# A change to a kernel

A Trainium2 kernel in Tile for eight cores. Each change is traced through the code before it is run; then its result is given, and at the end why.

## The inputs

From the reference program:

~~~python
D_MODEL = 1024
BATCH = 1
SEQ = 1024
DEPTH = 2
N_MEM = 256
A_HEADS = 4
A_QK_DIM = 64
A_V_DIM = 2 * A_QK_DIM
A_QK_COLS = A_HEADS * 2 * A_QK_DIM
A_WIDTH = A_HEADS * A_V_DIM
POOL_WINDOWS = (2, 4, 8, 16)
POOL_GROUPS = len(POOL_WINDOWS)
POOL_GROUP_DIM = (D_MODEL // 2) // POOL_GROUPS
POOL_WIDTH = POOL_GROUPS * POOL_GROUP_DIM
EVEN_IN = 2 * A_QK_COLS + A_WIDTH + POOL_WIDTH
EVEN_MIX = A_WIDTH + POOL_WIDTH
CONV_WIDTH = 3
CONV_DIM = D_MODEL
X_HEADS = 4
X_HEAD_DIM = D_MODEL // X_HEADS
D_FF = 4 * D_MODEL
REL_BUCKETS = 32
REL_MAX_EXACT = REL_BUCKETS // 2
REL_MAX_DIST = 128
Q_BLOCK = 128
N_EVEN = (DEPTH + 1) // 2
N_ODD = DEPTH // 2
EPS = 1e-6
kernel_name = "hybrid_diffattn_pool_shortconv_trunk"
_drawn_inputs = setup_float32
def setup_float32(seed: int = 0) -> dict:
    key = jax.random.key(0)
    ks = iter(jax.random.split(key, 32))
    f32 = jnp.float32
    def nrm(shape, scale):
        return jax.random.normal(next(ks), shape, f32) * scale
    def gain(shape):
        return 1.0 + nrm(shape, 0.02)
    return {
        "x": nrm((BATCH, SEQ, D_MODEL), 1.0),
        "mem": nrm((BATCH, N_MEM, D_MODEL), 1.0),
        "rel_bias": nrm((REL_BUCKETS, A_HEADS), 0.5),
        "mem_norm_g": gain((D_MODEL,)),
        "norm_mix_g": gain((DEPTH, D_MODEL)),
        "norm_xattn_g": gain((DEPTH, D_MODEL)),
        "norm_mlp_g": gain((DEPTH, D_MODEL)),
        "final_norm_g": gain((D_MODEL,)),
        "ab_w_in": nrm((N_EVEN, D_MODEL, EVEN_IN), D_MODEL ** -0.5),
        "ab_w_out": nrm((N_EVEN, EVEN_MIX, D_MODEL), EVEN_MIX ** -0.5),
        "lambda_q1": nrm((N_EVEN, A_QK_DIM), 0.1),
        "lambda_k1": nrm((N_EVEN, A_QK_DIM), 0.1),
        "lambda_q2": nrm((N_EVEN, A_QK_DIM), 0.1),
        "lambda_k2": nrm((N_EVEN, A_QK_DIM), 0.1),
        "subln_g": gain((N_EVEN, A_V_DIM)),
        "pool_w": nrm((N_EVEN, POOL_GROUPS, POOL_GROUP_DIM, POOL_GROUP_DIM), POOL_GROUP_DIM ** -0.5),
        "pool_scale": 1.0 + nrm((N_EVEN, POOL_WIDTH), 0.1),
        "conv_w_in": nrm((N_ODD, D_MODEL, 3 * CONV_DIM), D_MODEL ** -0.5),
        "conv_w": nrm((N_ODD, CONV_WIDTH, CONV_DIM), CONV_WIDTH ** -0.5),
        "conv_w_out": nrm((N_ODD, CONV_DIM, D_MODEL), CONV_DIM ** -0.5),
        "xattn_wq": nrm((DEPTH, D_MODEL, D_MODEL), D_MODEL ** -0.5),
        "xattn_wkv": nrm((DEPTH, D_MODEL, 2 * D_MODEL), D_MODEL ** -0.5),
        "xattn_wo": nrm((DEPTH, D_MODEL, D_MODEL), D_MODEL ** -0.5),
        "mlp_w1": nrm((DEPTH, D_MODEL, D_FF), D_MODEL ** -0.5),
        "mlp_w2": nrm((DEPTH, D_FF, D_MODEL), D_FF ** -0.5),
    }
def setup_float32(seed=0):
    import zlib
    import numpy as np
    out = dict(_drawn_inputs(seed))
    spreads = {}
    factors = {'mem_norm_g': 8.0,
     'norm_xattn_g': 8.0,
     'final_norm_g': 8.275,
     'lambda_q1': 8.0,
     'subln_g': 4.846,
     'norm_mlp_g': 2.817}
    for name, (base, spread) in spreads.items():
        noise = np.random.default_rng([zlib.crc32(name.encode()), seed]).standard_normal(out[name].shape)
        drawn = base * np.exp(spread * noise) if base else spread * noise
        out[name] = __import__('jax').numpy.asarray(drawn.astype(out[name].dtype))
    for name, factor in factors.items():
        out[name] = (out[name] * factor).astype(out[name].dtype)
    return out
def setup_inputs():
    return {k: jnp.asarray(v).astype(jnp.bfloat16) for k, v in setup_float32(0).items()}
~~~

## The kernel

This version passes the check below. Parts that the changes do not touch are left out, as marked.

~~~python
import math
import ml_dtypes
import numpy as np
import concourse.bass as bass
from concourse import mybir
from concourse.replica_groups import get_cc_xor_peer_info
BF = mybir.dt.bfloat16
FP = mybir.dt.float16
F32 = mybir.dt.float32
FR = mybir.dt.float32r
ACT = mybir.ActivationFunctionType
ALU = mybir.AluOpType
AX = mybir.AxisListType
G8 = [list(range(8))]
EPS = 1e-6
NEG = -1.0e30
def input_shard_spec():
    return {
        "mlp_w1": (None, None, "hbm"),
        "mlp_w2": (None, "hbm", None),
        "conv_w": (None, None, "hbm"),
        "conv_w_out": (None, "hbm", None),
        "mem": (None, "hbm", None),
        "xattn_wq": (None, None, ("core_a", "core_b")),
        "xattn_wo": (None, ("core_a", "core_b"), None),
    }
def _bucket(n):
    if n < 16:
        return n
    v = np.float32(np.log(np.float32(n) / np.float32(16))) / np.float32(math.log(8.0)) * np.float32(16)
    return min(16 + int(v), 31)
def _bias_table():
    e = np.zeros((33, 384), np.float32)
    for i in range(384):
        d = 255 - i
        if d < 0:
            e[32, i] = 1.0
        else:
            e[_bucket(d), i] += 8.0
            e[31, i] -= 8.0
    return e.astype(ml_dtypes.bfloat16)
def _bands():
    b = np.zeros((4, 128, 3, 128), np.float32)
    for g, w in enumerate((2, 4, 8, 16)):
        for t in range(128):
            for s in range(max(0, t - w + 1), t + 1):
                b[g, s, 0, t] = 1.0 / w
                b[g, s, 2, t] = 1.0 / min(t + 1, w)
            for s in range(t - w + 1, 0):
                b[g, s + 128, 1, t] = 1.0 / w
            b[g, t, 0, t] -= 1.0
            b[g, t, 2, t] -= 1.0
    return b.reshape(4, 128, 384).astype(np.float16)
def kernel(tc, ins, outs):
# ... lines 55 to 57 left out
    with ExitStack() as ctx:
        cp = ctx.enter_context(tc.tile_pool(name="const", bufs=1))
        ring = ctx.enter_context(tc.tile_pool(name="ring", bufs=6))
        wk = ctx.enter_context(tc.tile_pool(name="work", bufs=2))
        big = ctx.enter_context(tc.tile_pool(name="big", bufs=1))
        psB = ctx.enter_context(tc.tile_pool(name="psB", bufs=2, space=bass.MemoryType.PSUM))
        psT = ctx.enter_context(tc.tile_pool(name="psT", bufs=2, space=bass.MemoryType.PSUM))
        psA_ = tc.tile_pool(name="psA", bufs=2, space=bass.MemoryType.PSUM)
        psA = psA_.__enter__()
        dp = ctx.enter_context(tc.tile_pool(name="dr", bufs=1, space=bass.MemoryType.DRAM))
        SP, POOL = mybir.EngineType.SP, mybir.EngineType.Pool
        ctx.enter_context(tc.manual_schedule(engines={SP, POOL}))
        def after(inst, dep):
            tc.add_manual_dep(
                inst.ins,
                dep.ins.name,
                mybir.DependencyInfo(mybir.DependencyClass.Sync, mybir.DependencyReason.DATA),
                reason="DMA queue order",
            )
        def to_pair(cc, sem, dst, src):
            for arm in tc.SwitchCoreId([POOL]):
                p = get_cc_xor_peer_info(arm.logical, 1, node_id_4=arm.node_id_4)
                q = get_cc_xor_peer_info(arm.logical ^ 1, 1, node_id_4=arm.node_id_4)
                cc.remote_dma(dst, src, remote_sem=sem, pid=p.peer_pid, routing_id=p.peer_routing_id, dma_engine_mask=p.peer_dma_mask)
                cc.wait_inc(sem, bin(q.peer_dma_mask).count("1"), acquire=[dst])
        def to_first(cc, dst, src):
            for arm in tc.SwitchCoreId([POOL]):
                rank = arm.logical % 8
                first = arm.logical - rank
                if rank:
                    p = get_cc_xor_peer_info(arm.logical, rank, node_id_4=arm.node_id_4)
                    cc.remote_dma(dst[:, rank, :], src, remote_sem=cc.sems[rank // 4], pid=p.peer_pid, routing_id=p.peer_routing_id, dma_engine_mask=p.peer_dma_mask)
                else:
                    cc.wait_entry_barrier(synchronizes=[dst[:, 1:8, :]])
                    for z, ranks in enumerate((range(1, 4), range(4, 8))):
                        masks = [get_cc_xor_peer_info(first + r, r, node_id_4=arm.node_id_4).peer_dma_mask for r in ranks]
                        cc.wait_inc(cc.sems[z], sum(bin(m).count("1") for m in masks), acquire=[dst[:, ranks.start : ranks.stop, :]])
        def pa():
            return psA.tile([128, 1024], F32, tag="A", name="pA")
        def pair():
            return [psC.tile([128, 512], F32, tag="C", name="pC") for _ in range(2)]
        def pb():
            return psB.tile([128, 512], F32, tag="B", name="pB")
        def pt(dt=FP):
            return psT.tile([128, 1024], dt, tag="T", name="pT")
# ... lines 103 to 105 left out
        wz = cp.tile([128, 512], BF, name="wz")
        nc.vector.memset(wz[:], 0.0)
        def warm(ps, n):
            for _ in range(n):
                nc.tensor.matmul(ps[:, 0:512], lhsT=wz[:, 0:128], rhs=wz[:], start=True, stop=True)
        rows1 = cp.tile([16, 128], BF, name="rows1")
        rows2 = cp.tile([128, 128], BF, name="rows2")
        nc.vector.memset(rows2[:], 0.0)
        ident = cp.tile([128, 128], BF, name="ident_s")
        nc.sync.dma_start(out=ident[:], in_=ident_d[:, :])
        nc.sync.dma_start(out=rows1[0:16, :], in_=ins["norm_mix_g"].rearrange("l (k p) -> (l k) p", p=128))
        xs4 = big.tile([128, 4, 1024], BF, tag="sr", name="xs4")
        xts = [wk.tile([128, 1024], BF, tag="xt", name=f"xt{t}", bufs=4)[:] for t in range(4)] + [xs4[:, t, :] for t in range(4)]
        def xload(t):
            nc.sync.dma_start(out=xts[t], in_=ins["x"][0, t * 128 : (t + 1) * 128, :])
# ... lines 121 to 124 left out
        relc = cp.tile([32, 1], BF, name="relc")
        nc.gpsimd.dma_start(out=relc[:], in_=ins["rel_bias"][:, bass.ds(head, 1)])
        ebias = cp.tile([33, 384], BF, name="ebias_s")
# ... lines 128 to 139 left out
        band = cp.tile([128, 384], FP, name="band")
        nc.gpsimd.dma_start(out=band[:], in_=band_d[bass.ds(head, 1), :, :].rearrange("o p n -> (o p) n"))
        poolw = cp.tile([64, 128], BF, name="poolw")
        nc.gpsimd.dma_start(out=poolw[:], in_=ins["pool_w"][0].rearrange("g c d -> (g c) d")[bass.ds(pid * 64, 64), :])
        w_in = ins["ab_w_in"][0].rearrange("(k p) n -> p k n", p=128)
        LO = slice(64, 320)
        wr = big.tile([128, 8, 320], BF, tag="t3", name="wr")
        whi = big.tile([128, 8, 320], FP, tag="t6", name="whi")
        wlo = big.tile([128, 8, 256], BF, tag="e4a", name="wlo")
# ... lines 149 to 159 left out
            def part(i):
                if i == 0:
                    nc.sync.dma_start(out=wq3, in_=ins["xattn_wq"][l].rearrange("(k p) n -> p k n", p=128))
                elif i == 1:
                    nc.sync.dma_start(out=wk3[:, :, 0:256], in_=wkv[:, :, bass.ds(head * 256, 256)])
                elif i == 2:
                    nc.sync.dma_start(out=wk3[:, :, 256:512], in_=wkv[:, :, bass.ds(head * 256 + 1024, 256)])
                else:
                    nc.sync.dma_start(out=wo3, in_=ins["xattn_wo"][l].rearrange("(k p) n -> p k n", p=128))
            return part, wq3, wk3, wo3
        identh = cp.tile([128, 128], FP, name="identh")
        nc.vector.tensor_copy(identh[:], ident[:])
        identr = cp.tile([128, 128], FR, name="identr")
        nc.vector.tensor_copy(identr[:], ident[:])
        identf = cp.tile([128, 128], F32, name="identf")
        nc.vector.tensor_copy(identf[:], ident[:])
        onesf = cp.tile([128, 128], F32, name="onesf")
        nc.vector.memset(onesf[:], 1.0)
        epst = cp.tile([128, 1], F32, name="epst")
        nc.vector.memset(epst[:], EPS)
        nc.scalar.preload_act_table_set("natural_log_exp_and_others")
        def rsqrt(dst, src):
            nc.scalar.activation(dst, src, ACT.Ln, bias=epst[:])
            nc.scalar.activation(dst, dst, ACT.Exp, scale=-0.5)
        gT1 = cp.tile([128, 16], F32, name="gT1")
        gT = cp.tile([128, 128], F32, name="gT")
        def gcol(r, n=8):
            src = gT1 if r < 16 else gT
            return src[:, r : r + n].unsqueeze(2).to_broadcast([128, n, 128])
        def table_g_t(wqT, wq3, d):
            ps = pt(BF)
            for k in range(8):
                nc.tensor.transpose(ps[:, k * 128 : (k + 1) * 128], wq3[:, k, d * 128 : (d + 1) * 128], ident[:])
            nc.vector.tensor_copy(wqT[:, d, :], ps[:])
        def table_g_a(l, wq3):
            wqT = wk.tile([128, 2, 1024], FP, tag="wqT", name="wqT", bufs=1)
            for d in range(2):
                table_g_t(wqT, wq3, d)
            return [wqT]
        def table_g_k(l, wk3, g):
# ... lines 200 to 207 left out
            kT_ = wk.tile([128, 2, 2, 128], FP, tag="kvT", name="kT_")
# ... lines 209 to 213 left out
        def table_g_b(l, g):
            wqT, kT_ = g
            gg = wk.tile([128, 1024], FP if l else FR, tag="xt" if l else "gg", name="gg", bufs=4 if l else 1)
            nz = 2 if l == 0 else 1
            for c in range(2):
                gps = pb()
                for k in range(4):
                    for d in range(2):
                        for z in range(nz):
                            nc.tensor.matmul(
                                gps[:, k * 128 : (k + 1) * 128],
                                lhsT=wqT[:, d, (4 * c + k) * 128 : (4 * c + k + 1) * 128],
                                rhs=kT_[:, z, d, :],
                                start=(d == 0 and z == 0),
                                stop=(d == 1 and z == nz - 1),
                            )
                nc.vector.tensor_tensor(
                    out=gg[:, c * 512 : (c + 1) * 512].rearrange("p (k t) -> p k t", k=4),
                    in0=gps[:].rearrange("p (k t) -> p k t", k=4),
                    in1=gcol(16 + 8 * l + 4 * c, 4),
                    op=ALU.mult,
                )
            return gg
        def table_v(l, wk3, vps=None):
            vps = vps or pb()
            for d in range(2):
                for k in range(8):
                    nc.tensor.matmul(vps[:, d * 128 : (d + 1) * 128], lhsT=wk3[:, k, 256 + d * 128 : 384 + d * 128], rhs=memT[:, k, :], start=(k == 0), stop=(k == 7))
            vT_ = wk.tile([128, 2, 2, 128], FP, tag="kvT", name="vT_")[:, 0]
            nc.scalar.copy(vT_, vps[:, 0:256].rearrange("p (d t) -> p d t", d=2))
            return vT_
        def table_u(l, vT_, wo3):
            gu = wk.tile([128, 1024], FP, tag="gu", name="gu")
            for c in range(2):
                ups = pb()
                for d in range(2):
                    nc.tensor.matmul(ups[:], lhsT=vT_[:, d, :], rhs=wo3[:, d, c * 512 : (c + 1) * 512], start=(d == 0), stop=(d == 1))
                nc.scalar.copy(gu[:, c * 512 : (c + 1) * 512], ups[:])
            return gu
        h = big.tile([128, 1024], F32, name="h")
        def small(name):
            return wk.tile([128, 1], F32, tag=name, name=name, bufs=2)[:]
        def scaled(name, a, mul):
            t = small(name)
            nc.vector.tensor_scalar(out=t, in0=a, scalar1=mul, scalar2=None, op0=ALU.mult)
            return t
        def prescale(q, src=None):
            hs = wk.tile([128, 1024], F32, tag="msr", name="hs", bufs=1)
            nc.vector.tensor_scalar(out=hs[:], in0=h[:] if src is None else src, scalar1=q, scalar2=None, op0=ALU.mult)
            return hs
        def gather(dst, src, stream, dep=None):
            with tc.collective(replica_groups=G8, shared_outs=[dst], sems=1, stream=stream) as cc:
                if dep is not None:
                    after(nc.gpsimd.nop(), dep)
                inc = cc.remote_dma_broadcast_einops(dst, src[:], remote_sem=cc.sems[0], repeat="R p f -> S p R f")
                sent = nc.gpsimd.nop()
                cc.wait_inc(cc.sems[0], inc, acquire=[dst])
            return sent
        qkT = big.tile([128, 2, 1024], FR, tag="qr", name="qkT")
        qT = qkT[0:64, 0, :]
        kT = qkT[0:64, 1, :]
        vaug = big.tile([128, 8, 130], FP, tag="e4b", name="vaug")
        uu = big.tile([128, 8, 64], FP, name="uu")
        nc.vector.tensor_copy(vaug[:, :, 128:130], onesf[:, 0:16].rearrange("p (a b) -> p a b", b=2))
        memT = big.tile([128, 8, 128], FP, name="memT")
        meml = wk.tile([128, 8, 128], FP, tag="hTp", name="meml", bufs=1)
        PE, ACTE, DVE = mybir.EngineType.PE, mybir.EngineType.Activation, mybir.EngineType.DVE
        ctx.enter_context(tc.manual_schedule(engines={PE, ACTE, DVE}))
        xTs, r2s = {}, {}
        def xpose(c):
            xT = xTs[c] = ring.tile([128, 8, 256], BF, tag="w", name="xT")
            for s in range(2):
                ps = pt(BF)
                for k in range(8):
                    nc.tensor.transpose(ps[:, k * 128 : (k + 1) * 128], xts[2 * c + s][:, k * 128 : (k + 1) * 128], ident[:])
                nc.vector.tensor_copy(xT[:, :, s * 128 : (s + 1) * 128], ps[:].rearrange("p (k t) -> p k t", k=8))
        def square(src, acc):
            junk = wk.tile([128, 1024], BF, tag="junk", name="junk", bufs=1)
            return nc.scalar.activation(junk[:], src, ACT.Square, scale=1.0 / 32, accum_out=acc)
        def stats(c):
            ss2 = wk.tile([128, 2], F32, tag="ss2", name="ss2")
            square(xts[2 * c], ss2[:, 0:1])
            sq = square(xts[2 * c + 1], ss2[:, 1:2])
            r2s[c] = wk.tile([128, 2], F32, tag="r2", name="r2", bufs=4)
            rsqrt(r2s[c][:], ss2[:])
            return sq
        def vu_mm(c, vps, z):
            for s in range(2):
                for k in range(8):
                    n = (0, 64)[z]
                    nc.tensor.matmul(vps[s][:, n:192], lhsT=xTs[c][:, k, s * 128 : (s + 1) * 128], rhs=(whi[:, k, 0:192], wlo[:, k, 0:128])[z], start=(z == 0 and k == 0), stop=(z == 1 and k == 7))
        def vu_out(c, vps, ss=range(2)):
            for s in ss:
                t = 2 * c + s
                nc.scalar.activation(vaug[:, t, 0:128], vps[s][:, 64:192], ACT.Copy, scale=r2s[c][:, s : s + 1])
                nc.scalar.activation(uu[:, t, :], vps[s][:, 0:64], ACT.Copy, scale=r2s[c][:, s : s + 1])
        def qk_mm(c, qk, z):
            for k in range(8):
                nc.tensor.matmul(qk[:, 0:256], lhsT=(whi[:, k, 192:320], wlo[:, k, 128:256])[z], rhs=xTs[c][:, k, :], start=(z == 0 and k == 0), stop=(z == 1 and k == 7))
        def qk_out(c, qk):
            for s in range(2):
                nc.tensor.matmul(qk[:, 512 + s * 128 : 640 + s * 128], lhsT=r2s[c][:, s : s + 1].to_broadcast([128, 128]), rhs=identf[:], start=True, stop=True)
            rB = wk.tile([128, 256], F32, tag="zr", name="rB")
            nc.scalar.copy(rB[:], qk[:, 512:768])
            cs = slice(c * 256, (c + 1) * 256)
            nc.vector.tensor_tensor(out=qT[:, cs], in0=qk[0:64, 0:256], in1=rB[0:64, :], op=ALU.mult)
            nc.vector.tensor_tensor(out=kT[:, cs], in0=qk[64:128, 0:256], in1=rB[64:128, :], op=ALU.mult)
        def proj(c):
            vps = [pb(), pb()]
            vu_mm(c, vps, 0)
            vu_mm(c, vps, 1)
            vu_out(c, vps)
        def proj2(c):
            qk = pa()
            qk_mm(c, qk, 0)
            qk_mm(c, qk, 1)
            qk_out(c, qk)
        def scores(i):
# ... lines 332 to 342 left out
            mx = wk.tile([128, 1], F32, tag="mx", name="mx")
            nc.vector.tensor_reduce(out=mx[:], in_=sps[:, 0:nk], axis=AX.X, op=ALU.max)
            nm = wk.tile([128, 1], F32, tag="nm", name="nm")
            nc.vector.tensor_scalar(out=nm[:], in0=mx[:], scalar1=-0.125, scalar2=None, op0=ALU.mult)
            return sps, nm
        def expo(i, sps, nm):
            nk = (i + 1) * 128
            pr = wk.tile([128, 1024], FP, tag="xt", name="PR", bufs=4)
            nc.scalar.activation(pr[:, 0:nk], sps[:, 0:nk], ACT.Exp, bias=nm[:], scale=0.125)
            return pr
        def flip(i, pr):
# ... lines 354 to 357 left out
            pT_ = wk.tile([128, 1024], FP, tag="PT", name="PT")
# ... lines 359 to 366 left out
        snd_ = big.tile([128, 8, 192], F32, tag="t3", name="snd")
        snd, sndy = snd_[:, :, 0:128], snd_[:, :, 128:192].bitcast(FP)
        def values(i, pT_):
            ops = pb()
            for j in range(i + 1):
                nc.tensor.matmul(ops[:, 0:130], lhsT=pT_[:, j * 128 : (j + 1) * 128], rhs=vaug[:, j, :], start=(j == 0), stop=(j == i))
            rl = wk.tile([128, 1], F32, tag="rl", name="rl")
            nc.vector.reciprocal(rl[:], ops[:, 128:129])
            return nc.vector.tensor_scalar(out=snd[:, i, :], in0=ops[:, 0:128], scalar1=rl[:], scalar2=None, op0=ALU.mult)
        ptb = big.tile([64, 1024], FP, tag="on", name="ptb")
        def pool_a():
            pps = pa()
            for t in range(8):
                ts_ = slice(t * 128, (t + 1) * 128)
                bm = band[:, 256:384] if t == 0 else band[:, 0:128]
                nc.tensor.matmul(pps[0:64, ts_], lhsT=uu[:, t, :], rhs=bm, start=True, stop=(t == 0))
                if t:
                    nc.tensor.matmul(pps[0:64, ts_], lhsT=uu[:, t - 1, :], rhs=band[:, 128:256], start=False, stop=True)
            nc.scalar.copy(ptb[:, 0:512], pps[0:64, 0:512])
            nc.vector.tensor_copy(ptb[:, 512:1024], pps[0:64, 512:1024])
        def pool_b():
            yps = pa()
            for c in range(2):
                nc.tensor.matmul(yps[:, c * 512 : (c + 1) * 512], lhsT=poolw[:], rhs=ptb[:, c * 512 : (c + 1) * 512], start=True, stop=True)
            y3 = yps[:].rearrange("p (s t) -> p s t", s=8)
            nc.scalar.activation(sndy, y3, ACT.Copy, scale=gT[:, 81:82])
        def load_half(ap, c, name):
            w = ring.tile([128, 4096], BF, tag="w", name=name)
            w3 = w[:].rearrange("p (k n) -> p k n", k=4)
            return w3, nc.sync.dma_start(out=w3, in_=ap[c * 512 : (c + 1) * 512, :].rearrange("(k p) n -> p k n", p=128))
        def load_cols(ap, c0, name):
            w = ring.tile([128, 4096], BF, tag="w", name=name)
            w3 = w[:].rearrange("p (k n) -> p k n", k=8)
            return w3, nc.sync.dma_start(out=w3, in_=ap.rearrange("(k p) n -> p k n", p=128)[:, :, c0 : c0 + 512])
# ... lines 401 to 406 left out
        for cols in (slice(0, 192), slice(192, 320)):
# ... lines 408 to 410 left out
            nc.vector.tensor_tensor(out=whi[:, 0:4, cols], in0=wr[:, 0:4, cols], in1=gT1[:, 0:4].unsqueeze(2).to_broadcast([128, 4, n]), op=ALU.mult)
        def low(ks):
            for k in ks:
                nc.vector.scalar_tensor_tensor(out=wlo[:, k], in0=wr[:, k, LO], scalar=gT1[:, k : k + 1], in1=whi[:, k, LO], op0=ALU.mult, op1=ALU.subtract)
        vps0 = [pb(), pb()]
        vu_mm(0, vps0, 0)
        relb = cp.tile([33, 128], BF, name="relb")
        nc.vector.memset(relb[:], NEG)
        relf = cp.tile([32, 1], F32, name="relf")
# ... lines 420 to 424 left out
        bvec = cp.tile([128, 2, 384], BF, name="bvec")
        nc.vector.tensor_copy(bvec[:, 0, :], bps[:, 0:384])
        nc.vector.tensor_tensor(out=bvec[:, 1, :], in0=bps[:, 0:384], in1=bvec[:, 0, :], op=ALU.subtract)
        bdr = dp.tile([2, 128, 384], BF, name="bdr")
        nc.gpsimd.dma_start(out=bdr[:].rearrange("z p n -> p z n"), in_=bvec[:])
        biasT = cp.tile([128, 2, 256], BF, name="biasT")
# ... lines 431 to 434 left out
        mt = wk.tile([128, 1024], BF, tag="gu", name="mt")
        nc.sync.dma_start(out=mt[:], in_=ins["mem"][0])
        tw0_ = big.tile([128, 2, 4096], BF, tag="allu", name="tw0_")
# ... lines 438 to 453 left out
        def score(i):
            prs[i] = expo(i, *scores(i))
        def turn(i):
            pts[i] = flip(i, prs[i])
# ... lines 458 to 460 left out
        ssm = wk.tile([128, 1], F32, tag="ss", name="ssm", bufs=4)
        square(mt[:], ssm[:])
        rm = wk.tile([128, 1], F32, tag="rm", name="rm")
        rsqrt(rm[:], ssm[:])
        proj2(1)
        ms = wk.tile([128, 1024], FR, tag="msr", name="ms", bufs=1)
# ... lines 467 to 474 left out
        lamp = cp.tile([128, 2], F32, name="lamp")
        nc.vector.tensor_tensor(out=lamp[:], in0=gT[:, 82:84], in1=gT[:, 84:86], op=ALU.mult)
        mf = wk.tile([128, 8, 128], F32, tag="msr", name="mf", bufs=1)
        g0 = [wk.tile([128, 2, 1024], FP, tag="wqT", name="wqT0", bufs=1)]
        def mem_T(c):
            mps = pb()
            b = slice(4 * c, 4 * c + 4)
            for k in range(4 * c, 4 * c + 4):
                nc.tensor.matmul(mps[:, (k - 4 * c) * 128 : (k - 4 * c + 1) * 128], lhsT=ms[:, k * 128 : (k + 1) * 128], rhs=identr[:], start=True, stop=True)
            nc.vector.tensor_tensor(out=mf[:, b], in0=mps[:].rearrange("p (k t) -> p k t", k=4), in1=gcol(48 + 4 * c, 4), op=ALU.mult)
            nc.scalar.copy(memT[:, b], mf[:, b])
# ... lines 486 to 502 left out
        allg = big.tile([128, 8, 1024], FR, tag="allg", name="allg")
# ... lines 504 to 510 left out
        lame = cp.tile([128, 2], F32, name="lame")
        nc.scalar.activation(lame[:], lps[:, 0:2], ACT.Exp)
        neglam = cp.tile([128, 1], F32, name="neglam")
# ... lines 514 to 537 left out
        xo = big.tile([128, 1024], BF, tag="t2", name="xo")
# ... lines 539 to 541 left out
        tw1 = table_weights(1, ring.tile([128, 4096], BF, tag="w", name="wqo"), ring.tile([128, 4096], BF, tag="w", name="wkk")[:])
# ... lines 543 to 545 left out
        g1 = [wk.tile([128, 2, 1024], FP, tag="wqT", name="wqT1", bufs=1)]
# ... lines 547 to 550 left out
        psC = ctx.enter_context(tc.tile_pool(name="psC", bufs=4, space=bass.MemoryType.PSUM))
        rcv = big.tile([128, 8, 192], F32, tag="qr", name="rcv")
# ... lines 553 to 555 left out
        allu = big.tile([128, 8, 1024], FP, tag="allu", name="allu")
        gather(allu[:], gu0, "ag")
        dconv = big.tile([128, 12, 128], FP, tag="t6", name="dconv")
        for i in range(12):
            nc.gpsimd.tensor_scalar(out=dconv[:, i, :], in0=ident[:], scalar1=gT[:, 56 + i : 57 + i], scalar2=None, op0=ALU.mult)
        mixT = wk.tile([128, 8, 128], FP, tag="hT", name="mixT")
        r4 = rcv[:, :, 0:128].rearrange("p (h m) f -> p h m f", m=2)
        ry4 = rcv[:, :, 128:192].bitcast(FP).rearrange("p (h m) f -> p h m f", m=2)
        od = wk.tile([128, 4, 128], F32, tag="zr", name="od")
# ... lines 565 to 569 left out
        osq = wk.tile([128, 4, 128], F32, tag="zr", name="osq")
        oss = big.tile([128, 4], F32, name="oss")
# ... lines 572 to 574 left out
        ps = pair()
        def mix_mm(ks, start, stop):
            for c in range(2):
                for k in ks:
                    nc.tensor.matmul(ps[c][:], lhsT=mixT[:, k, :], rhs=(wob, woa)[k // 4][:, k % 4, c * 512 : (c + 1) * 512], start=(start and k == ks[0]), stop=(stop and k == ks[-1]))
        mix_mm((4, 5, 6, 7), True, False)
        on = big.tile([128, 4, 128], FR, tag="on", name="on")
        nc.vector.tensor_tensor(out=on[:], in0=od[:], in1=oss[:].unsqueeze(2).to_broadcast([128, 4, 128]), op=ALU.mult)
        ops_ = pb()
        for k in range(4):
            nc.tensor.matmul(ops_[:, k * 128 : (k + 1) * 128], lhsT=on[:, k, :], rhs=identr[:], start=True, stop=True)
        nc.vector.tensor_scalar(
            out=mixT[:, 0:4, :], in0=ops_[:, 0:512].rearrange("p (k t) -> p k t", k=4), scalar1=gT[:, 80:81], scalar2=0.8, op0=ALU.mult, op1=ALU.mult
        )
        table_g_t(g1[0], tw1[1], 1)
        mix_mm((0, 1, 2, 3), False, True)
        table_g_k(1, tw1[2], g1)
        def next_T(make_hb, grow, fr=False):
            hb = wk.tile([128, 1024], FR if fr else FP, tag="msr" if fr else "xt", name="hb", bufs=1 if fr else 4)
            hT = wk.tile([128, 8, 128], FR if fr else FP, tag="gg" if fr else "hT", name="hT", bufs=1 if fr else 2)
            tps = []
            ss = wk.tile([128, 2], F32, tag="ss2", name="ssh")
            def squares(c):
                junk = wk.tile([128, 1024], BF, tag="junk", name="junk", bufs=1)
                nc.scalar.activation(junk[:, half(c)], hb[:, half(c)], ACT.Square, scale=1.0 / 32, accum_out=ss[:, c : c + 1])
            for c in range(2):
                make_hb(hb, c)
                if fr:
                    squares(c)
                tp = pb() if fr else pt()
                for k in range(4):
                    o, i = slice(k * 128, (k + 1) * 128), slice((4 * c + k) * 128, (4 * c + k + 1) * 128)
                    if fr:
                        nc.tensor.matmul(tp[:, o], lhsT=hb[:, i], rhs=identr[:], start=True, stop=True)
                    else:
                        nc.tensor.transpose(tp[:, o], hb[:, i], identh[:])
                tps.append(tp)
                if c == 0 and not fr:
                    for k in range(4):
                        o = slice(k * 128, (k + 1) * 128)
                        if grow is not None:
                            nc.scalar.activation(hT[:, k, :], tp[:, o], ACT.Copy, scale=(gT1 if grow < 16 else gT)[:, grow + k : grow + k + 1])
                        elif k == 0:
                            nc.scalar.copy(hT[:, 0:4, :], tp[:, 0:512].rearrange("p (k t) -> p k t", k=4))
            for c in range(2):
                d, p3 = hT[:, 4 * c : 4 * c + 4, :], tps[c][:, 0:512].rearrange("p (k t) -> p k t", k=4)
                if not fr:
                    squares(c)
                    if c == 0:
                        continue
                if grow is not None:
                    nc.vector.tensor_tensor(out=d, in0=p3, in1=gcol(grow + 4 * c, 4), op=ALU.mult)
                elif fr and c:
                    nc.scalar.copy(d, p3)
                else:
                    nc.vector.tensor_copy(d, p3)
            return hT, ss
        def half(c):
            return slice(c * 512, (c + 1) * 512)
        def under(ps, mq, hs):
            def make(hb, c):
                nc.vector.scalar_tensor_tensor(out=hb[:, half(c)], in0=ps[c][:], scalar=mq, in1=hs[:, half(c)], op0=ALU.mult, op1=ALU.add)
            return make
        def add_h(ps, pre, m=None):
            for c in range(2):
                if m is None:
                    nc.vector.tensor_tensor(out=h[:, half(c)], in0=ps[c][:], in1=pre[:, half(c)], op=ALU.add)
                else:
                    nc.vector.scalar_tensor_tensor(out=h[:, half(c)], in0=ps[c][:], scalar=m, in1=pre[:, half(c)], op0=ALU.mult, op1=ALU.add)
        def rstd_h():
            ss = wk.tile([128, 2], F32, tag="ss2", name="ssh")
            for c in range(2):
                cs = slice(c * 512, (c + 1) * 512)
                junk = wk.tile([128, 1024], BF, tag="junk", name="junk", bufs=1)
                nc.scalar.activation(junk[:, cs], h[:, cs], ACT.Square, scale=1.0 / 32, accum_out=ss[:, c : c + 1])
                if c == 0:
                    eb = small("eb")
                    nc.vector.tensor_scalar(out=eb, in0=ss[:, 0:1], scalar1=EPS, scalar2=None, op0=ALU.add)
            r = small("rq")
            nc.scalar.activation(r, ss[:, 1:2], ACT.Ln, bias=eb)
            nc.scalar.activation(r, r, ACT.Exp, scale=-0.5)
            return r
        def rho_of(ss, q):
            eb = small("eb")
            if q is None:
                nc.vector.tensor_scalar(out=eb, in0=ss[:, 0:1], scalar1=EPS, scalar2=None, op0=ALU.add)
            else:
                nc.vector.tensor_scalar(out=eb, in0=q, scalar1=q, scalar2=EPS, op0=ALU.mult, op1=ALU.mult)
                nc.vector.tensor_tensor(out=eb, in0=eb, in1=ss[:, 0:1], op=ALU.add)
            r = small("rho")
            nc.scalar.activation(r, ss[:, 1:2], ACT.Ln, bias=eb)
            nc.scalar.activation(r, r, ACT.Exp, scale=-0.5)
            return r
        def xattn(l, hT, ss, q, allg, allu, complete_h, filler=None):
            rho = rho_of(ss, q)
            sps = [pb(), pb()]
            for c in range(2):
                for k in range(8):
                    nc.tensor.matmul(sps[c][:], lhsT=hT[:, k, :], rhs=allg[:, 4 * c : 4 * c + 4, k * 128 : (k + 1) * 128], start=(k == 0), stop=(k == 7))
            pT8 = wk.tile([128, 8, 128], FP, tag="pT8", name="pT8", bufs=1)
            exs, lss, pns = [], [], []
            for c in range(2):
                sp = sps[c]
                mx = wk.tile([128, 2], F32, tag="xmx", name="xmx")
                nc.vector.tensor_reduce(out=mx[:], in_=sp[:].rearrange("p (a m) -> p a m", a=2), axis=AX.X, op=ALU.max)
                if c == 0:
                    ne = scaled("ne", rho, -1.0 / 16)
                    e = scaled("re", rho, 1.0 / 16)
                nb = wk.tile([128, 2], F32, tag="xnb", name="xnb")
                nc.vector.tensor_scalar(out=nb[:], in0=mx[:], scalar1=ne, scalar2=None, op0=ALU.mult)
                ex = wk.tile([128, 512], FP, tag="xex", name="xex")
                ls = wk.tile([128, 2], F32, tag="xls", name="xls")
                for a in range(2):
                    nc.scalar.activation(ex[:, a * 256 : (a + 1) * 256], sp[:, a * 256 : (a + 1) * 256], ACT.Exp, bias=nb[:, a : a + 1], scale=e, accum_out=ls[:, a : a + 1])
                exs.append(ex)
                lss.append(ls)
            q2 = small("q2")
            if q is None:
                nc.vector.tensor_scalar(out=q2, in0=rho, scalar1=1.0 / 16, scalar2=None, op0=ALU.mult)
            else:
                nc.vector.tensor_scalar(out=q2, in0=rho, scalar1=q, scalar2=1.0 / 16, op0=ALU.mult, op1=ALU.mult)
            if filler is not None:
                filler()
            ps = pair()
            if filler is None:
                warm(ps[0], 7)
            def weigh(c):
                rl = wk.tile([128, 2], F32, tag="xrl", name="xrl")
                nc.vector.reciprocal(rl[:], lss[c][:])
                pn = wk.tile([128, 512], FP, tag="xpn", name="xpn")
                for a in range(2):
                    nc.vector.tensor_scalar(out=pn[:, a * 256 : (a + 1) * 256], in0=exs[c][:, a * 256 : (a + 1) * 256], scalar1=rl[:, a : a + 1], scalar2=None, op0=ALU.mult)
                pns.append(pn)
            def turn8(c):
                tp = pt()
                for k in range(4):
                    nc.tensor.transpose(tp[:, k * 128 : (k + 1) * 128], pns[c][:, k * 128 : (k + 1) * 128], identh[:])
                nc.vector.tensor_copy(pT8[:, 4 * c : 4 * c + 4, :], tp[:, 0:512].rearrange("p (k t) -> p k t", k=4))
            def attend(n, ks):
                for k in ks:
                    nc.tensor.matmul(ps[n][:], lhsT=pT8[:, k, :], rhs=allu[:, k, half(n)], start=(k == 0), stop=(k == 7))
            weigh(0)
            turn8(0)
            weigh(1)
            attend(0, range(4))
            turn8(1)
            complete_h()
            hs = prescale(q2)
            attend(1, range(4))
            attend(0, range(4, 8))
            attend(1, range(4, 8))
            return ps, q2, hs
        def exchange(make):
            hTp = wk.tile([128, 8, 128], FP, tag="hTp", name="hTp", bufs=1)
            with tc.collective(replica_groups=G8, shared_outs=[hTp[:]], sems=1, stream="px", alternate_barrier_sems=True) as cc:
                hT, ss = make()
                to_pair(cc, cc.sems[0], hTp[:], hT[:])
            return hT, hTp, ss
        def swap_sums(theirs, mine):
            prt = big.tile([128, 2, 512], FP, tag="sr", name="prt")
            rp = big.tile([128, 2, 512], FP, tag="qr", name="rp")
            with tc.collective(replica_groups=G8, shared_outs=[rp[:]], sems=1, stream="px", alternate_barrier_sems=True) as cc:
                ps = theirs()
                nc.scalar.copy(prt[:, 0, :], ps[0][:])
                nc.vector.tensor_copy(prt[:, 1, :], ps[1][:])
                to_pair(cc, cc.sems[0], rp[:], prt[:])
            return mine(), rp[:].rearrange("p n f -> p (n f)")
        def mlp(l, x_ps, q, hs, w1s, mid=None, between=None, loads=None):
            while len(w1s) < 4:
                w1s.append(load_cols(ins["mlp_w1"][l], len(w1s) * 512, "w1c")[0])
            hT, hTp, ss = exchange(lambda: next_T(under(x_ps, q, hs), 32 + 8 * l))
            add_h(x_ps, h)
            aT = [big.tile([128, 16, 128], FP, tag=t, name="aT") for t in ("e4a", "e4b")]
            def first(c, s):
                z = pb()
                src = (hT, hTp)[s]
                for f in range(4):
                    for k in range(8):
                        nc.tensor.matmul(z[:, f * 128 : (f + 1) * 128], lhsT=w1s[c][:, k, f * 128 : (f + 1) * 128], rhs=src[:, k, :], start=(k == 0), stop=(k == 7))
                zr = wk.tile([128, 512], F32, tag="zr", name="zr")
                res = nc.scalar.activation(zr[:], z[:], ACT.Relu)
                z3 = zr[:].rearrange("p (k t) -> p k t", k=4)
                nc.vector.tensor_tensor(out=aT[s][:, 4 * c : 4 * c + 4, :], in0=z3, in1=z3, op=ALU.mult)
                return res
            after(nc.sync.nop(), first(0, 0))
            w2a = big.tile([128, 2, 4, 1024], BF, tag="allu", name="w2a")
            w2s = [w2a[:, c] for c in range(2)]
            for c in range(2):
                nc.sync.dma_start(out=w2s[c], in_=ins["mlp_w2"][l][c * 512 : (c + 1) * 512, :].rearrange("(k p) n -> p k n", p=128))
            for c in range(2, 4):
                w, last_w2 = load_half(ins["mlp_w2"][l], c, "w2c")
                w2s.append(w)
            if mid is not None:
                mid()
            first(1, 0)
            first(0, 1)
            rho = rho_of(ss, q)
            m = small("m")
            nc.vector.tensor_tensor(out=m, in0=rho, in1=rho, op=ALU.mult)
            for c in range(1, 4):
                if c < 3:
                    first(c + 1, 0)
                first(c, 1)
            if between is not None:
                between(last_w2)
            def second(s):
                ps = pair()
                for n in range(2):
                    for k in range(16):
                        mm = nc.tensor.matmul(ps[n][:], lhsT=aT[s][:, k, :], rhs=w2s[k // 4][:, k % 4, n * 512 : (n + 1) * 512], start=(k == 0), stop=(k == 15))
                        if s == 0 and n == 0 and k == 7 and loads is not None:
                            after(nc.sync.nop(), mm)
                            loads()
                return ps
            ps, rp = swap_sums(lambda: second(1), lambda: second(0))
            for c in range(2):
                cs = slice(c * 512, (c + 1) * 512)
                nc.vector.scalar_tensor_tensor(out=h[:, cs], in0=rp[:, cs], scalar=m, in1=h[:, cs], op0=ALU.mult, op1=ALU.add)
            add_h(ps, h, m)
        def conv():
            r = rstd_h()
            def make(hb, c):
                if c == 0:
                    warm(pb(), 8)
                nc.vector.tensor_scalar(out=hb[:, half(c)], in0=h[:, half(c)], scalar1=r, scalar2=None, op0=ALU.mult)
            src = exchange(lambda: next_T(make, 8))
            q = scaled("q2", r, 1.0 / 16)
            zx = big.tile([128, 2, 4, 130], FP, tag="t3", name="zx")
            bT = big.tile([128, 2, 4, 128], FP, tag="mixT", name="bT")
            byT = wk.tile([128, 2, 4, 128], FP, tag="hT", name="byT")
            def third(wc, s, then=None):
                p = pb()
                for f in range(4):
                    for k in range(8):
                        mm = nc.tensor.matmul(p[:, f * 128 : (f + 1) * 128], lhsT=wc[:, k, f * 128 : (f + 1) * 128], rhs=src[s][:, k, :], start=(k == 0), stop=(k == 7))
                    if f == 1 and then is not None:
                        after(nc.sync.nop(), mm)
                        then()
                return p
            edge = big.tile([128, 16], FP, name="edge")
            hal = big.tile([128, 10, 16], FP, name="hal")
            nc.vector.memset(hal[:, 0:2, :], 0.0)
            with tc.collective(replica_groups=G8, shared_outs=[hal[:, 2:10, :]], sems=1, stream="halo") as cc:
                for s in range(2):
                    pc = third(wcs[0], s, more_loads if s == 0 else None)
                    cs_ = wk.tile([128, 512], F32, tag="zr", name="zr")
                    nc.scalar.copy(cs_[:], pc[:])
# ... lines 822 to 830 left out
            def gate(s):
                p = third(wcs[2], s)
                nc.scalar.copy(bT[:, s], p[:].rearrange("p (k t) -> p k t", k=4))
            def taps(s):
                slot, e0 = ((pid + 2 * par, 8), (pid + 2 - 2 * par, 0))[s]
                nc.vector.tensor_copy(zx[:, s, :, 0:2], hal[:, bass.ds(slot, 1), e0 : e0 + 8].rearrange("p o (k t) -> p (o k) t", t=2))
                yp = pb()
                for k in range(4):
                    for i in range(3):
                        nc.tensor.matmul(yp[:, k * 128 : (k + 1) * 128], lhsT=dconv[:, i * 4 + k, :], rhs=zx[:, s, k, i : i + 128], start=(i == 0), stop=(i == 2))
                nc.vector.tensor_tensor(out=byT[:, s], in0=yp[:].rearrange("p (k t) -> p k t", k=4), in1=bT[:, s], op=ALU.mult)
            def conv_out(s):
                ps = pair()
                for c in range(2):
                    for k in range(4):
                        nc.tensor.matmul(ps[c][:], lhsT=byT[:, s, k, :], rhs=wcs[3][:, k, c * 512 : (c + 1) * 512], start=(k == 0), stop=(s == 1 and k == 3))
                return ps
            def theirs():
                gate(1)
                taps(1)
                gate(0)
                taps(0)
                return conv_out(1)
            def mine():
                return conv_out(0)
            hs = prescale(q)
            ps, rp = swap_sums(theirs, mine)
            for c in range(2):
                nc.tensor.matmul(ps[c][:], lhsT=identh[:], rhs=rp[:, half(c)], start=False, stop=True)
            return ps, q, hs
        def first_hb(hb, c):
            nc.vector.tensor_tensor(out=hb[:, half(c)], in0=ps[c][:], in1=xo[:, half(c)], op=ALU.add)
        hT, ss = next_T(first_hb, None, True)
        gg1 = table_g_b(1, g1)
        tv = []
        x_ps, q, hs = xattn(0, hT, ss, None, allg, allu, lambda: add_h(ps, xo), lambda: tv.append(table_v(1, tw1[2])))
        tabs = []
        def gather1(dep):
            both = big.tile([128, 2, 8, 1024], FP, tag="allg", name="both")
            gather(both[:, 0], gg1, "ag", dep)
            tabs.append(both)
        par = pid % 2
        wcs, w1b = [], []
        def load_conv(c0):
            w = ring.tile([128, 4096], BF, tag="w", name="wcc")[:].rearrange("p (k n) -> p k n", k=8)
            nc.sync.dma_start(out=w, in_=ins["conv_w_in"][0].rearrange("(k p) n -> p k n", p=128)[:, :, bass.ds(par * 512 + c0, 512)])
            wcs.append(w)
        def conv_loads():
            load_conv(1024)
            load_conv(2048)
        def more_loads():
            load_conv(0)
            wcs.append(load_half(ins["conv_w_out"][0], 0, "wco")[0])
        gf = cp.tile([128, 1024], BF, name="gf")
        def w1_loads(cs):
            for c in cs:
                w1b.append(load_cols(ins["mlp_w1"][1], c * 512, "w1c")[0])
        def last_loads():
            w1_loads(range(2, 4))
            nc.sync.dma_start(out=gf[:], in_=ins["final_norm_g"].rearrange("(o n) -> o n", o=1).to_broadcast([128, 1024]))
        gu1 = []
        mlp(0, x_ps, q, hs, w1a, lambda: gu1.append(table_u(1, tv[0], tw1[3])), gather1, conv_loads)
        ps, q, hs = conv()
        after(nc.sync.nop(), gather(tabs[0][:, 1], gu1[0], "ag"))
        last_loads()
        warm(pb(), 4)
        hT, ss = next_T(under(ps, q, hs), None)
        iq = small("iq")
        nc.vector.reciprocal(iq, q)
        def conv_h():
            for c in range(2):
                nc.vector.scalar_tensor_tensor(out=h[:, half(c)], in0=hs[:, half(c)], scalar=iq, in1=ps[c][:], op0=ALU.mult, op1=ALU.add)
        x_ps, q2, hs2 = xattn(1, hT, ss, q, tabs[0][:, 0], tabs[0][:, 1], conv_h)
        mlp(1, x_ps, q2, hs2, w1b)
        every = big.tile([128, 8, 1024], BF, tag="allg", name="every")
        nc.gpsimd.memset(every[:], 0.0)
        y = wk.tile([128, 1024], BF, tag="hT", name="y")
        with tc.collective(replica_groups=G8, shared_outs=[every[:]], sems=2, stream="fin") as cc:
            r = rstd_h()
            hg = wk.tile([128, 1024], F32, tag="msr", name="hg", bufs=1)
            for c in range(2):
                nc.vector.tensor_tensor(out=hg[:, half(c)], in0=h[:, half(c)], in1=gf[:, half(c)], op=ALU.mult)
            nc.scalar.activation(y[:, half(0)], hg[:, half(0)], ACT.Copy, scale=r)
            nc.vector.tensor_scalar(out=y[:, half(1)], in0=hg[:, half(1)], scalar1=r, scalar2=None, op0=ALU.mult)
            to_first(cc, every, y[:])
        ov = out[0].rearrange("(r p) f -> p r f", p=128)
# ... lines 917 to 920 left out
~~~

## The check

Each version is built for the chip and then run in the instruction-level simulator with its race detector on. The run must end, and the outputs must be finite and agree with the reference within bounds. A version can fail by a data race, a semaphore race, a deadlock, NaN or inf, wrong values, a read of memory that it has not written, or a refusal by the build. The simulator fills memory that was never written with NaN and refuses most reads of bytes that still belong to an earlier tile. Tile gives a tile its slot at its first write; tiles of one tag take their slots in the order in which the code first writes them, while other ready work may be reordered; a deadlock over slots is found when the kernel is built.

## Change 1, to the kernel above

~~~diff
--- before.py
+++ after.py
@@ -103,11 +103,11 @@
         ident_d = nc.inline_tensor(np.eye(128, dtype=np.float32).astype(ml_dtypes.bfloat16), name="ident")
         ebias_d = nc.inline_tensor(_bias_table(), name="ebias")
         band_d = nc.inline_tensor(_bands(), name="bands")
-        wz = cp.tile([128, 512], BF, name="wz")
+        wz = cp.tile([128, 128], BF, name="wz")
         nc.vector.memset(wz[:], 0.0)
         def warm(ps, n):
             for _ in range(n):
-                nc.tensor.matmul(ps[:, 0:512], lhsT=wz[:, 0:128], rhs=wz[:], start=True, stop=True)
+                nc.tensor.matmul(ps[:, 0:512], lhsT=wz[:, 0:128], rhs=wz[:, 0:1].to_broadcast([128, 512]), start=True, stop=True)
         rows1 = cp.tile([16, 128], BF, name="rows1")
         rows2 = cp.tile([128, 128], BF, name="rows2")
         nc.vector.memset(rows2[:], 0.0)
@@ -597,46 +597,58 @@
             def squares(c):
                 junk = wk.tile([128, 1024], BF, tag="junk", name="junk", bufs=1)
                 nc.scalar.activation(junk[:, half(c)], hb[:, half(c)], ACT.Square, scale=1.0 / 32, accum_out=ss[:, c : c + 1])
-            for c in range(2):
-                make_hb(hb, c)
-                if fr:
-                    squares(c)
-                tp = pb() if fr else pt()
-                for k in range(4):
+            def turn_in(tp, c, ks):
+                for k in ks:
                     o, i = slice(k * 128, (k + 1) * 128), slice((4 * c + k) * 128, (4 * c + k + 1) * 128)
                     if fr:
                         nc.tensor.matmul(tp[:, o], lhsT=hb[:, i], rhs=identr[:], start=True, stop=True)
                     else:
                         nc.tensor.transpose(tp[:, o], hb[:, i], identh[:])
-                tps.append(tp)
-                if c == 0 and not fr:
-                    for k in range(4):
-                        o = slice(k * 128, (k + 1) * 128)
-                        if grow is not None:
-                            nc.scalar.activation(hT[:, k, :], tp[:, o], ACT.Copy, scale=(gT1 if grow < 16 else gT)[:, grow + k : grow + k + 1])
-                        elif k == 0:
-                            nc.scalar.copy(hT[:, 0:4, :], tp[:, 0:512].rearrange("p (k t) -> p k t", k=4))
-            for c in range(2):
-                d, p3 = hT[:, 4 * c : 4 * c + 4, :], tps[c][:, 0:512].rearrange("p (k t) -> p k t", k=4)
-                if not fr:
-                    squares(c)
-                    if c == 0:
-                        continue
+            def out_of(tp, c, ks):
+                n = len(ks)
+                d = hT[:, 4 * c + ks[0] : 4 * c + ks[0] + n, :]
+                p3 = tp[:, ks[0] * 128 : (ks[0] + n) * 128].rearrange("p (k t) -> p k t", k=n)
                 if grow is not None:
-                    nc.vector.tensor_tensor(out=d, in0=p3, in1=gcol(grow + 4 * c, 4), op=ALU.mult)
+                    nc.vector.tensor_tensor(out=d, in0=p3, in1=gcol(grow + 4 * c + ks[0], n), op=ALU.mult)
                 elif fr and c:
                     nc.scalar.copy(d, p3)
                 else:
                     nc.vector.tensor_copy(d, p3)
+            if fr:
+                for c in range(2):
+                    make_hb(hb, c, (0, 512))
+                    squares(c)
+                    tps.append(pb())
+                    turn_in(tps[c], c, range(4))
+                for c in range(2):
+                    out_of(tps[c], c, range(4))
+                return hT, ss
+            make_hb(hb, 0, (0, 512))
+            tps = [pt(), pt()]
+            turn_in(tps[0], 0, range(4))
+            if grow is None:
+                nc.scalar.copy(hT[:, 0:4, :], tps[0][:, 0:512].rearrange("p (k t) -> p k t", k=4))
+            else:
+                for k in range(4):
+                    nc.scalar.activation(hT[:, k, :], tps[0][:, k * 128 : (k + 1) * 128], ACT.Copy, scale=(gT1 if grow < 16 else gT)[:, grow + k : grow + k + 1])
+            for z in range(2):
+                make_hb(hb, 1, (256 * z, 256 * z + 256))
+                turn_in(tps[1], 1, range(2 * z, 2 * z + 2))
+            for z in range(2):
+                out_of(tps[1], 1, range(2 * z, 2 * z + 2))
+            for c in range(2):
+                squares(c)
             return hT, ss
         def half(c):
             return slice(c * 512, (c + 1) * 512)
         def under(ps, mq, hs):
-            def make(hb, c):
-                nc.vector.scalar_tensor_tensor(out=hb[:, half(c)], in0=ps[c][:], scalar=mq, in1=hs[:, half(c)], op0=ALU.mult, op1=ALU.add)
+            def make(hb, c, cols):
+                a, b = cols
+                o = slice(c * 512 + a, c * 512 + b)
+                nc.vector.scalar_tensor_tensor(out=hb[:, o], in0=ps[c][:, a:b], scalar=mq, in1=hs[:, o], op0=ALU.mult, op1=ALU.add)
             return make
-        def add_h(ps, pre, m=None):
-            for c in range(2):
+        def add_h(ps, pre, m=None, cs=range(2)):
+            for c in cs:
                 if m is None:
                     nc.vector.tensor_tensor(out=h[:, half(c)], in0=ps[c][:], in1=pre[:, half(c)], op=ALU.add)
                 else:
@@ -716,10 +728,14 @@
             weigh(0)
             turn8(0)
             weigh(1)
+            complete_h(0)
             attend(0, range(4))
             turn8(1)
-            complete_h()
-            hs = prescale(q2)
+            hs = wk.tile([128, 1024], F32, tag="hs2", name="hs", bufs=1)
+            for c in range(2):
+                if c:
+                    complete_h(1)
+                nc.vector.tensor_scalar(out=hs[:, half(c)], in0=h[:, half(c)], scalar1=q2, scalar2=None, op0=ALU.mult)
             attend(1, range(4))
             attend(0, range(4, 8))
             attend(1, range(4, 8))
@@ -793,10 +809,11 @@
             add_h(ps, h, m)
         def conv():
             r = rstd_h()
-            def make(hb, c):
+            def make(hb, c, cols):
                 if c == 0:
                     warm(pb(), 8)
-                nc.vector.tensor_scalar(out=hb[:, half(c)], in0=h[:, half(c)], scalar1=r, scalar2=None, op0=ALU.mult)
+                o = slice(c * 512 + cols[0], c * 512 + cols[1])
+                nc.vector.tensor_scalar(out=hb[:, o], in0=h[:, o], scalar1=r, scalar2=None, op0=ALU.mult)
             src = exchange(lambda: next_T(make, 8))
             q = scaled("q2", r, 1.0 / 16)
             zx = big.tile([128, 2, 4, 130], FP, tag="t3", name="zx")
@@ -858,12 +875,12 @@
             for c in range(2):
                 nc.tensor.matmul(ps[c][:], lhsT=identh[:], rhs=rp[:, half(c)], start=False, stop=True)
             return ps, q, hs
-        def first_hb(hb, c):
+        def first_hb(hb, c, cols):
             nc.vector.tensor_tensor(out=hb[:, half(c)], in0=ps[c][:], in1=xo[:, half(c)], op=ALU.add)
         hT, ss = next_T(first_hb, None, True)
         gg1 = table_g_b(1, g1)
         tv = []
-        x_ps, q, hs = xattn(0, hT, ss, None, allg, allu, lambda: add_h(ps, xo), lambda: tv.append(table_v(1, tw1[2])))
+        x_ps, q, hs = xattn(0, hT, ss, None, allg, allu, lambda c: add_h(ps, xo, None, (c,)), lambda: tv.append(table_v(1, tw1[2])))
         tabs = []
         def gather1(dep):
             both = big.tile([128, 2, 8, 1024], FP, tag="allg", name="both")
@@ -897,9 +914,8 @@
         hT, ss = next_T(under(ps, q, hs), None)
         iq = small("iq")
         nc.vector.reciprocal(iq, q)
-        def conv_h():
-            for c in range(2):
-                nc.vector.scalar_tensor_tensor(out=h[:, half(c)], in0=hs[:, half(c)], scalar=iq, in1=ps[c][:], op0=ALU.mult, op1=ALU.add)
+        def conv_h(c):
+            nc.vector.scalar_tensor_tensor(out=h[:, half(c)], in0=hs[:, half(c)], scalar=iq, in1=ps[c][:], op0=ALU.mult, op1=ALU.add)
         x_ps, q2, hs2 = xattn(1, hT, ss, q, tabs[0][:, 0], tabs[0][:, 1], conv_h)
         mlp(1, x_ps, q2, hs2, w1b)
         every = big.tile([128, 8, 1024], BF, tag="allg", name="every")
~~~

### Trace

1. Hunks, in order.
   - `wz` shrinks from [128, 512] to [128, 128] BF (const pool). `warm` streams `wz[:, 0:1].to_broadcast([128, 512])`.
   - `next_T` is split into `turn_in` and `out_of`. The non-`fr` path does half 1 of `hb` in two 256-column pieces and puts both `squares` last. Tags touched: T, B, `xt`, `msr`, `hT`, `gg`, `junk`, `ss2`.
   - `under`'s maker takes `cols`; `add_h` takes `cs`.
   - `xattn` calls `complete_h(0)` before `attend(0, range(4))`. `hs` moves from tag `msr` to a new tag `hs2`, [128, 1024] F32, bufs=1, written in halves.
   - `conv`'s `make`, `first_hb`, the layer-0 lambda and `conv_h` get the new signatures.

2. `warm`. Could the operand be illegal or unwritten? `nc.vector.memset(wz[:], 0.0)` still writes all 128 columns. `lhsT=wz[:, 0:128]` is the whole tile. The moving operand has one partition dimension and a step-0 free dimension of 512, and step and count are plain element fields along the partition. N=512 F32 fills exactly one 2 KiB bank. The product is zero, as before, and in `xattn` the zeros in `ps[0]` are replaced by `attend`'s k=0 matmul with `start=True`. Closed.

3. Space. The new tag costs 4096 bytes and `wz` returns 768. Does that still fit? Printed tiles per partition, before the change, small ones at 32 bytes:
   - big: sr 8192, t3 6144, t6 5120, e4a 4096, e4b 4096, h 4096, qr 8192, uu 1024, memT 2048, on 2048, allu 16384, allg 32768, t2 2048, mixT 2048, oss/edge/hal 384. Sum 98688.
   - ring: 6 × 8192 = 49152.
   - work: xt 8192; wqT, gg, gu, msr, zr, PT, hT 4096 each; kvT, hTp, junk, pT8, xex, xpn 2048 each. Sum 49152. About 42 small slots add 1344.
   - const: about 11008.

   The total is 209344 before and 212672 after. The Trainium skill's SBUF page gives about 208 KiB usable, which is 212992. The printed tiles fit narrowly; with the old `wz` they would exceed it by several hundred bytes. Left-out lines may hold further small tiles, so this sum is not a proof. It shows no overflow from printed lines.

4. `next_T`, `fr` path, c=0 then c=1. `make_hb(hb, c, (0, 512))` reaches `first_hb`, which writes `half(c)`. Then come `squares(c)`, `tps.append(pb())` and four matmuls into columns 0..511 of that bank. After both trips, `out_of` takes c=0 on VectorE and c=1 on ScalarE, with n=4 and `p3` of [128, 4, 128]. Only two B tiles are used for two B slots. The operations and their order match the old ones. Closed.

5. `next_T`, non-`fr`. `tps = [pt(), pt()]` names two tiles of [128, 1024] FP, 2 KiB each, for two T slots; their first writes come in order, c=0 then c=1. The trips for half 1 are:
   - z=0: hb columns 512..767 are written, and transposes k=0,1 go to tp columns 0..255.
   - z=1: hb columns 768..1023 are written, and transposes k=2,3 go to tp columns 256..511.

   Could VectorE read the bank of `tps[1]` while TensorE writes it? Both `out_of` calls stand after all four transposes. VectorE's program order is hb z=0, hb z=1, `out_of` z=0, `out_of` z=1. Tile serializes two engines on one bank of a tensor. The transposes wait only for hb, which VectorE issues before any wait on TensorE, so no cycle forms. A transpose clears the bank's written-bits, but the data stays and nothing accumulates there. Closed.

6. Indices in `out_of` with c=1: z=0 gives `hT[:, 4:6]`, tp columns 0:256 and `gcol(grow+4, 2)`; z=1 gives `hT[:, 6:8]`, tp columns 256:512 and `gcol(grow+6, 2)`. For grow=8 these start at 12 and 14, ending at 16 in `gT1`, which has 16 columns. For grow=32 and 40 the last ranges are 38:40 and 46:48 in `gT`. All broadcasts are [128, 2, 128]. With grow None, the `tensor_copy` branch is taken. Half 0 of `hT` comes from ScalarE as before. All eight blocks are written.

7. Late `squares`. They read `hb`, complete by then, and write `ss[:, 0:1]` and `ss[:, 1:2]`; `rho_of` reads `ss` later. The single `junk` tile is reused in order on ScalarE. `conv` ignores the second result in `src`, using only `src[0]` and `src[1]`: `exchange` returns `hT, hTp, ss`, and `third` indexes 0 and 1. Closed.

8. Makers. `under` with c=1, cols (256, 512): `o` is 768:1024 and `ps[1][:, 256:512]` matches. In `conv`, half 0 is asked for once, so `warm(pb(), 8)` still runs once. `prescale` remains for `conv`.

9. `xattn` layer 0. Does `complete_h(0)` touch a moved buffer? The lambda reads the outer `ps` (the mix result), finished before `first_hb`. With `xattn`'s own pair, four C slots hold both pairs. VectorE meets `complete_h(0)` before `turn8(1)`'s copy and it needs no later TensorE work, so no slot cycle appears. `hs` half 0 is formed from `h[:, 0:512]` after `complete_h(0)`; half 1 follows `complete_h(1)`. `q2` is set before both.

10. `xattn` layer 1. `conv_h(c)` reads the outer `hs` (conv's `prescale`, tag `msr`), `iq` and conv's `ps`. The names are not rebound before the call, since the result goes to `x_ps, q2, hs2`. The new `hs` no longer competes for `msr`. `hs2` holds layer 0's tile until `mlp(0)`'s `next_T` has read it, long before layer 1's first write. `hg` takes `msr` after `conv_h`'s reads. In `msr`, the `fr` `hb` precedes conv's tile. No tile is read after its slot passes on.

11. `add_h` without `cs` still does both halves in `mlp`. No collective, semaphore or wait is altered; `to_pair` still follows the completed `hT`.

12. Weighing. Every moved access has its producer earlier under the same name, and no ordering, bank or index fault was found. The riskiest access is the new `hs2` tile, for space: the smaller `wz` brings the printed sum to 212672 bytes of about 208 KiB, with unseen small tiles as the residual risk. The forecast is that the version passes; a refusal for space is the leading alternative.

Verdict before the run: it passes the check (chance of passing: 86 in 100).

### Result

The version passed the check.

## Why change 1 passed

A near version deadlocked:

~~~text
concourse.bass_interp.DeadlockException: Deadlock detected!
Tile hs_6291 (needed by I-6292, InstTensorScalarPtr from kernel.py::726) is waiting for a slot of tag 'msr' of pool 'work' (bufs=1); all of that tag's slots are held by hs_5016.
If the tiles on a line above must be live at the same time, raise bufs= for their tag or give some of them another tag.
Core 0, ins I-6293, InstTensorScalarPtr from kernel.py::905 deadlocked waiting for instruction I-6292, InstTensorScalarPtr from kernel.py::726 to start in instruction I-6293
[cut]
~~~

From that version to this one (the hunks that bear on the fault; 5 others are left out):

~~~diff
--- before.py
+++ after.py
@@ -720,5 +732,5 @@
             attend(0, range(4))
             turn8(1)
-            hs = wk.tile([128, 1024], F32, tag="msr", name="hs", bufs=1)
+            hs = wk.tile([128, 1024], F32, tag="hs2", name="hs", bufs=1)
             for c in range(2):
                 if c:
~~~

The easiest place to break is the interleaved loop in layer 1's `xattn`. Half 0 of the new `hs` is written before `complete_h(1)`. There `complete_h` is `conv_h`, which reads the outer `hs` that `conv` made with `prescale(q)` in tag `msr`, bufs=1. Conv's tile is therefore still needed for half 1 when the new tile first needs a slot.

The line that keeps this right is `hs = wk.tile([128, 1024], F32, tag="hs2", name="hs", bufs=1)`: the two tiles no longer share a slot.

In the near version that line said `tag="msr"`. The message shows the result: `hs_6291`, wanted by I-6292, waits for `msr`, whose only slot `hs_5016` holds. I-6293, the next `conv_h` piece, waits for I-6292 to start. VectorE is manually scheduled, so the order stands, and `hs_5016` cannot be released before I-6293 has read it. That `hs_5016` is conv's tile is inferred from the code.

In the kernel before the change, `complete_h()` ran both halves before `prescale(q2)`, so the old tile's last read came first. The rule comes from the message and the stated slot rule: a one-buffer tag's next tile waits for the holder's last use. The smaller `wz` helps to pay for the extra 4096 bytes.

On a chip. No chip run of this version is shown, and a pass in the simulator leaves that open.

The trace in hindsight. The forecast was right. Step 10 decided it with "the new `hs` no longer competes for `msr`", but did not spell out that half 0's write would precede `conv_h(1)`'s read of the old tile. Step 5 is false in "which VectorE issues before any wait on TensorE": `under` reads `in0=ps[c][:, a:b]`, which `attend`'s matmuls write in `mlp` and conv's matmuls write before layer 1's `xattn`, so those VectorE instructions do wait on TensorE. The matmuls are issued earlier, so no cycle follows. Step 7 misnames the unused item: `exchange` returns `hT, hTp, ss`, so what `conv` ignores is the third item of `src`, not the second; its conclusion stands. Step 3's sums recount correctly: 209344 before, 212672 after, narrowly under about 208 KiB, and several hundred bytes over with the old `wz`. The pass settles its doubt about left-out small tiles: the build found room.

To carry over. When a whole-tile operation is split into halves interleaved with reads of an older tile, check whether the new tile's first write now precedes the older tile's last read. If so, and both share a bufs=1 tag on an engine whose order is fixed by `manual_schedule`, the build deadlocks: give one its own tag, raise `bufs=`, or put the older tile's last read first.
